# A change to a kernel

A Trainium2 kernel in raw Bass. Each change is traced through the code before it is run; then its result is given, and at the end why.

## The inputs

From the reference program:

~~~python
D_MODEL = 1024
BATCH = 1
SEQ = 256
DEPTH = 2
N_CONV_LAYERS = DEPTH // 2
N_ATTN_LAYERS = DEPTH - N_CONV_LAYERS
N_HEADS = 8
HEAD_DIM = D_MODEL // (2 * N_HEADS)
V_HEAD_DIM = 2 * HEAD_DIM
CONV_WIDTH = 31
FFN_CONV_WIDTH = 3
D_FF = ((8 * D_MODEL // 3 + 255) // 256) * 256
N_BUCKETS = 32
MAX_DISTANCE = 128
MAX_EXACT = N_BUCKETS // 2
Q_BLOCK = 128
EPS = 1e-6
N_MIXERS = 2
CHUNK = 64
RMS_EPS = 1e-6
RWKV_HEAD = 64
RWKV_HEADS = D_MODEL // RWKV_HEAD
DECAY_LORA = max(32, int(round(1.8 * D_MODEL ** 0.5 / 32)) * 32)
A_LORA = max(32, int(round(1.8 * D_MODEL ** 0.5 / 32)) * 32)
GATE_LORA = max(32, int(round(0.6 * D_MODEL ** 0.8 / 32)) * 32)
GN_EPS = 64e-5
N_SHIFT_MIX = 6
SGU_BLOCK = 128
D_SGU = D_MODEL
SGU_GROUPS = 8
SGU_GROUP_DIM = D_SGU // SGU_GROUPS
LN_EPS = 1e-5
D_FF_2 = -(-8 * D_MODEL // (3 * 256)) * 256
N_A = (DEPTH + 1) // N_MIXERS + (0 if N_MIXERS == 2 else 0)
N_B = DEPTH // N_MIXERS
_drawn_inputs = setup_inputs
def setup_inputs(seed=0):
    out = dict(first_inputs(seed))
    for name, value in second_inputs(seed + 1).items():
        if name != "x":
            out[name + "_2"] = value
    return out
def setup_inputs(seed=0):
    import zlib
    import numpy as np
    out = dict(_drawn_inputs(seed))
    spreads = {}
    factors = {'cm_b1': 2.966, 'rwkv_gn_b_2': 3.584, 'sgu_b_in_2': 4.847, 'sgu_ln_b_2': 8.0}
    for name, (base, spread) in spreads.items():
        noise = np.random.default_rng([zlib.crc32(name.encode()), seed]).standard_normal(out[name].shape)
        drawn = base * np.exp(spread * noise) if base else spread * noise
        out[name] = __import__('jax').numpy.asarray(drawn.astype(out[name].dtype))
    for name, factor in factors.items():
        out[name] = (out[name] * factor).astype(out[name].dtype)
    return out
~~~

## The kernel

This version passes the check below. Parts that the changes do not touch are left out, as marked.

~~~python
from contextlib import ExitStack
import math
import numpy as np
import concourse.bass as bass
from concourse import mybir
F32 = mybir.dt.float32
F32R = mybir.dt.float32r
ALU = mybir.AluOpType
ACT = mybir.ActivationFunctionType
AX_X = mybir.AxisListType.X
ds = bass.ds
P = 128
D = 1024
T = 256
# ... lines 15 to 18 left out
TURNS = 288
WAVES = TURNS // 2
WT = 3
HEADS = 8
HEAD_DIM = 64
# ... lines 24 to 30 left out
LORA = 64
# ... lines 32 to 55 left out
BESIDE_UNITS = {"conv_up": ([1, 1, 1, 1],) * 4, "conv_down": ([2, 1, 1, 0],) * 2, "ffn0_up": ([1, 0, 0, 0],) * (FC // 2),
                "ffn0_down": ([2, 1, 2, 0],) * 4, "att_v": ([1, 1, 1, 1],) * 2, "att_k": ([1, 1, 1, 0],) * 2,
                "att_q": ([1, 1, 1, 0],) * 2, "att_out": ([1, 1, 1, 0], [1, 1, 0, 0])}
LOOPED = "ffn0_up"
# ... lines 60 to 89 left out
COL = {}
# ... lines 91 to 97 left out
CCOL = {}
_at = 0
for _n, _c in CONSTS:
    CCOL[_n] = _at
    _at += _c
NCONST = _at
TABLES = [("of_taps", 2 * TURNS), ("to_waves", 2 * TURNS), ("from_waves", WT * T)]
for _n, _c in TABLES:
    CCOL[_n] = _at
# ... lines 107 to 109 left out
def constants():
# ... lines 111 to 123 left out
    put("eps", np.tile([[EPS, LN_EPS, GN_EPS]], (P, 1)))
# ... lines 125 to 132 left out
    for h in range(2):
        at = h * P + s
        half = np.concatenate([wave(np.cos, at), (-1.0) ** at, -wave(np.sin, at)[:, 1:]], 1)
        out[:, CCOL["to_waves"] + h * TURNS:CCOL["to_waves"] + (h + 1) * TURNS] = half
    at = np.arange(T)[:, None]
# ... lines 138 to 143 left out
def program(nc, w8, w11, wmod, par, con, xin, relb, crow, lora_in, lora_out, sgu_ws, sgu_bs, out):
    scratch = nc.dram_tensor("rel_bias_rows", (HEADS, 384), F32, kind="Internal").ap()
    with ExitStack() as ctx:
        used = {}
        def S(name):
            if name not in used:
                used[name] = ctx.enter_context(nc.semaphore(name))
            return used[name]
# ... lines 152 to 158 left out
        UW = KT_DOWN * P
# ... lines 160 to 164 left out
        X = fixed("X", [P, DC, T])
        par_sb = fixed("par_sb", [P, NPAR])
        con_sb = fixed("con_sb", [P, NCONST])
        root_at = top[0]
        root = fixed("root", [P, 2, T])
# ... lines 170 to 185 left out
        def at(place, name, shape, dt=F32, plus=0):
            return nc.alloc_sbuf_tensor_at(name, shape, dt, offset=arena + (int(place * F) + plus) // 32 * 32)
        Y = at(0, "Y", [P, DC, T])
        SQ = at(1, "SQ", [P, DC, T])
# ... lines 190 to 218 left out
        cL = at(5, "cL", [P, WT, T], F32R, plus=7680)
        wave_re = at(5, "wave_re", [P, TURNS], plus=10752)
        spectrum = at(5, "spectrum", [P, 2, WT * P], plus=11904)
        PH = at(5, "PH", [P, DC, T], F32R)
        PL = at(6, "PL", [P, DC, T], F32R)
        K = at(7, "K", [P, DC, T])
# ... lines 225 to 231 stand in the diff
        aT = at(3, "aT", [P, 2, T], plus=2048)
        O = at(4, "O", [P, HEADS, T])
        H = at(1, "H", [P, DC, T + 1])
        XX = at(0, "XX", [P, DC, T])
        RH2 = at(4, "RH2", [P, DC, T], F32R)
        RL2 = at(5, "RL2", [P, DC, T], F32R)
# ... lines 238 to 258 left out
        BLK, NB, MAT = 32, 4, 2 * RH
# ... lines 260 to 265 left out
        half = 2 * 4 * UW
        VR = nc.alloc_sbuf_tensor_at("VR", [P, 2, D], F32, offset=hi_at)
        Btok = nc.alloc_sbuf_tensor_at("Btok", [P, 2, D], F32, offset=lo_at)
        X32 = nc.alloc_sbuf_tensor_at("X32", [P, MAT, BLK], F32, offset=hi_at + half)
        X64 = (nc.alloc_sbuf_tensor_at("X64a", [P, RH, 2 * BLK], F32, offset=hi_at + half + 4096),
               at(1, "X64b", [P, RH, 2 * BLK], plus=4096))
        Zs = (nc.alloc_sbuf_tensor_at("Zs_a", [P, 2, 4, RN], F32, offset=hi_at + half + 8192),
              nc.alloc_sbuf_tensor_at("Zs_b", [P, 2, 4, RN], F32, offset=hi_at + half))
        Us = (nc.alloc_sbuf_tensor_at("Us_a", [P, 2, 4, RN], F32, offset=lo_at + half + 8192),
              nc.alloc_sbuf_tensor_at("Us_b", [P, 2, 4, RN], F32, offset=hi_at + half + 2048))
        apk = (nc.alloc_sbuf_tensor_at("apk_a", [P, 2, 4, 2 * P], F32, offset=lo_at + half),
# ... lines 277 to 287 left out
        ps01, ps23, ps45 = (ctx.enter_context(nc.psum_tensor(n, [P, 1024], F32)) for n in ("ps01", "ps23", "ps45"))
        PS = [x[:, 512 * n:512 * (n + 1)] for x in (ps01, ps23, ps45) for n in range(2)]
# ... lines 290 to 299 left out
        eps, ln_eps, gn_eps = (con_sb[:, CCOL["eps"] + n:CCOL["eps"] + n + 1] for n in range(3))
        ident, ones, heads_ones = const("ident"), const("ones"), const("heads")
# ... lines 302 to 388 left out
        def _(sp):
# ... lines 390 to 406 left out
            def distance_biases():
                sp.wait_ge(S("bias_rows"), 1)
                sp.dma_start(scratch, xt[0:HEADS].rearrange("p a t -> p (a t)")[:, 0:384]).then_inc(S("rows_stored"), 16)
# ... lines 410 to 412 left out
                sp.dma_start(biasrev[:], skewed).then_inc(S("bias_landed"), 16)
# ... lines 414 to 424 left out
            for m in range(MOD_START):
                load_mod(m, SLOT_OF[m])
                if m == 1:
                    sp.dma_start(con_sb[:, 0:EARLY], con[:, 0:EARLY]).then_inc(con_landed, 16)
# ... lines 429 to 431 left out
                if m == 9:
                    sp.dma_start(of_taps[:].rearrange("p a f -> p (a f)"),
                                 con[:, CCOL["of_taps"]:CCOL["of_taps"] + 2 * TURNS]).then_inc(S("filter_table"), 16)
# ... lines 435 to 437 left out
            def body(name, i):
                for r in range(SLOTS):
# ... lines 440 to 448 left out
                    if name == "conv_up" and isinstance(i, int) and i == 0 and r == SLOTS - 1:
                        sp.dma_start(tables[:], con[:, CCOL["to_waves"]:NTABLES]).then_inc(S("late_landed"), 16)
# ... lines 451 to 453 left out
            for name in NAMES:
                if name == "conv_down":
                    sp.dma_start(con_sb[:, EARLY:NCONST], con[:, EARLY:NCONST]).then_inc(S("late_landed"), 16)
# ... lines 457 to 461 left out
                else:
                    bodies(sp, name, lambda i, last: body(name, i), peel_first=True,
                           peel_all=(name in BESIDE_UNITS and name != LOOPED))
# ... lines 465 to 469 left out
        def _(pe):
# ... lines 471 to 553 left out
            def layer(name, oh, ol, between=None, peel_first=False, fresh=False, after_chunk=None, beside=0, amid=None,
                      peel_all=False, together=False):
                kt, start = TILES[name], START[name]
                down = kt == KT_DOWN
                def body(i, last):
                    both = together and isinstance(i, int) and i == 0
                    if both:
                        two_units(name, oh, ol, fresh, after_chunk, beside)
                        for r in range(2):
                            if between and start:
                                between(i, r)
                    for r in range(2 if both else 0, SLOTS):
                        u = start + 4 * i + r
                        k0 = kt * (r % 2) if down else 0
                        bank = PS[r - r % 2 if down else r]
                        pe.wait_ge(lo_made, u + 1)
                        if not (fresh and isinstance(i, int) and i == 0):
                            wait(pe, evac_done, u - 3)
                        elif r == 0:
                            pe.wait_ge(evac_done, start)
                        for k in range(kt):
                            if r == 0 or (down and r == 1):
                                pe.wait_ge(S("hidden_split") if down else operand_ready, ready_at[name] + k0 + k + 1)
                            w = slice(k * P, (k + 1) * P)
                            first = k == 0 and (not down or r % 2 == 0)
                            final = k == kt - 1 and (not down or r % 2 == 1)
                            pe.matmul(bank[:, 0:T], lo[:, r, w], oh[:, k0 + k], start=first, stop=False)
                            pe.matmul(bank[:, 0:T], hi[:, r, w], ol[:, k0 + k], start=False, stop=False)
                            ins = pe.matmul(bank[:, 0:T], hi[:, r, w], oh[:, k0 + k], start=False, stop=final)
                            if amid and k == kt // 2 - 1:
                                amid(i, r)
                            if after_chunk and isinstance(i, int) and i == 0 and r < 3:
                                after_chunk(r, k)
                            if beside and isinstance(i, int) and i == 0 and r == 0 and k < kt - 1:
                                keep_busy(1, 7, beside)
                        ins.then_inc(mm_done, 1)
                        if between:
                            between(i, r)
                bodies(pe, name, body, peel_first=together or peel_first, peel_all=peel_all)
# ... lines 593 to 596 left out
            def spread_inverse(key, x):
                pe.wait_ge(S("inverse_made"), INVERSES[key])
                for h in range(2):
                    ins = pe.matmul(SPREAD[:, x * T + h * P:x * T + (h + 1) * P], tok[:, x, 2 + h:3 + h].to_broadcast([P, P]),
                                    ident, start=True, stop=True)
# ... lines 602 to 623 left out
            def out_layer(name, oh, ol, n, then, between=None, after_chunk=None):
# ... lines 625 to 639 left out
                token_sums(0, SQ[:, DC - 1], False, True).then_inc(S("ystat_done"), 1)
# ... lines 641 to 661 left out
            layer("conv_up", OH, OL, between_conv_units, amid=amid_conv_unit, peel_all=True, together=True)
            def bias_rows(i, r):
                if i == 0 and r == 1:
                    pe.wait_ge(S("late_landed"), 64)
                    pe.matmul(PS[7][0:HEADS, 0:384], small[0:32, 16:24], con_sb[0:32, CCOL["bucket"]:CCOL["bucket"] + 384],
# ... lines 667 to 684 left out
            for c in range(DC):
                pe.wait_ge(S("centred_sq"), c + 1)
                ins = pe.matmul(PS[6][:, 0:T], ones, SQ[:, c], start=(c == 0), stop=(c == DC - 1))
# ... lines 688 to 698 left out
            def transposes(count, src, banks, base):
                for g in range(count):
                    if g >= len(banks):
                        pe.wait_ge(S("turned_copied"), base + g - len(banks) + 1)
                    for q in range(4):
                        ins = pe.transpose(PS[banks[g % len(banks)]][:, q * P:(q + 1) * P], src(g, q), ident)
                    ins.then_inc(S("turned"), 1)
            pe.wait_ge(evac_done, START["att_k"])
            transposes(4, lambda g, q: V[:, 4 * (g % 2) + q, (g // 2) * P:(g // 2 + 1) * P], (4, 5, 6, 7), 0)
            layer("att_q", PH, PL)
            pe.wait_ge(evac_done, START["att_out"])
            pe.wait_ge(S("turned_copied"), 4)
            pe.matmul(PS[5][:, 0:2], ones, small[:, 2:4], start=True, stop=True).then_inc(S("lam_sum"), 1)
            NA = 2 * HEADS
            def scores(n):
# ... lines 714 to 725 stand in the diff
            for n in range(NA + 2):
                if n + 1 < NA:
                    scores(n + 1)
                if 1 <= n <= NA:
                    m = n - 1
                    pe.wait_ge(S("att_probs"), m + 1)
                    if m == 1:
                        pe.wait_ge(S("lam_ready"), 1)
                    wait(pe, S("aT_copied"), m - 1)
                    for kb in range(m % 2 + 1):
                        ins = pe.transpose(PS[4 + m % 2][:, kb * P:(kb + 1) * P], aa[:, m % 2, kb * P:(kb + 1) * P], ident)
                    ins.then_inc(S("aT_done"), 1)
                if n >= 2:
                    m = n - 2
                    pe.wait_ge(S("aT_copied"), m + 1)
                    wait(pe, S("o_copied"), m - 1)
                    for kb in range(m % 2 + 1):
                        ins = pe.matmul(PS[6 + m % 2][:, 0:P], VT[:, kb, (m // 2) * P:(m // 2 + 1) * P],
                                        aT[:, m % 2, kb * P:(kb + 1) * P], start=(kb == 0), stop=(kb == m % 2))
                    ins.then_inc(S("pv_done"), 1)
            for c in range(HEADS):
                pe.wait_ge(S("osq_ready"), c + 1)
                w = CCOL["whole_row"] + 7 - c
                ins = pe.matmul(PS[0][0:HEADS, 0:T], con_sb[:, w:w + HEADS], SQ[:, c], start=(c == 0), stop=(c == HEADS - 1))
            ins.then_inc(S("ostat_done"), 1)
            keep_busy(4, 7)
            pe.wait_ge(S("oinv_ready"), 1)
            for c in range(HEADS):
                wait(pe, S("o_normed"), c - 2)
                pe.matmul(PS[5 + c % 3][:, 0:T], ident[:, c:c + 1].to_broadcast([P, P]), inv[:, 0],
                          start=True, stop=True).then_inc(S("o_spread"), 1)
            out_layer("att_out", OH, OL, 2, 6)
            norm(3, 7)
# ... lines 759 to 767 left out
            def half_sums(dst, src, c):
                w = CCOL["half_row"] + 14 - 2 * c
                return pe.matmul(dst, con_sb[:, w:w + RH], src, start=(c == 0), stop=(c == DC - 1))
            def spread_halves(dst, head_rows, rows, c):
                return pe.matmul(dst, head_rows[:, c * P:(c + 1) * P], rows, start=True, stop=True)
            def kk_sum(c):
                pe.wait_ge(S("kksq_ready"), c + 1)
                half_sums(PS[4][0:RH, 0:T], (root, inv)[c % 2][:, 0], c).then_inc(S("kk_summed"), 1)
# ... lines 776 to 797 left out
            for j in range(3 * DC):
                bank = PS[5 + j % 3]
                wait(pe, S("lora2_used"), j - 2)
                if j < 2 * DC:
                    c, b = j // 2, j % 2
                    rows = slice(LORA * b, LORA * (b + 1))
                    pe.wait_ge(S("lora1_used"), b + 1)
                    ins = pe.matmul(bank[:, 0:T], l2[rows, 0, c * P:(c + 1) * P], root[rows, 0], start=True, stop=True)
                else:
                    c = j - 2 * DC
                    pe.wait_ge(S("lora1_used"), 4)
                    pe.matmul(bank[:, 0:T], l2[:, 1, c * P:(c + 1) * P], root[:, 1], start=True, stop=False)
# ... lines 810 to 820 left out
            def diagonal_products(half_of):
                for odd in range(2):
                    wait(pe, S("dg_made"), 4 * half_of + 2 * odd)
                    for q in range(4):
                        for j in range(NB):
                            for tb, b in ((0, 2 * half_of + odd), (1, 2 * half_of + 1 - odd)):
                                rows, c, blk = rows_of(b), 4 * half_of + q, slice(BLK * j, BLK * (j + 1))
# ... lines 828 to 866 left out
            def gram(tb, g, qs, even_k, odd_k, even_b, odd_b):
                to = (g, even_k, even_b), (g + 1, odd_k, odd_b)
                for q in qs:
                    n = q - qs[0]
                    for b, pk, pb in to:
                        rows, tok, c = rows_of(b), slice(tb * P, (tb + 1) * P), 4 * (b // 2) + q
                        pe.matmul(PS[pk[n // 2]][:, (n % 2) * T:(n % 2 + 1) * T], Kt_[rows, c, tok],
                                  AR[rows, c, tb].rearrange("p a t -> p (a t)"), start=True, stop=True)
                    for b, pk, pb in to:
                        rows, tok, c = rows_of(b), slice(tb * P, (tb + 1) * P), 4 * (b // 2) + q
# ... lines 877 to 1076 left out
        def _(act):
            def weights_hi(name, i, r, kt):
# ... lines 1079 to 1082 left out
                act.activation(hi[:, s, 0:kt * P], raw[:, s, 0:kt * P], ACT.Copy).then_inc(hi_made, 1)
# ... lines 1084 to 1086 left out
            def layer(name, evacuate, peel_first=False, hold=False, peel_all=False, made=0, third=False):
                start, kt, nxt = START[name], TILES[name], next_tiles(name)
                def body(i, last):
                    for r in range(SLOTS):
                        if isinstance(i, int) and i == 0 and r < made:
                            pass
                        elif not (last and r >= LEAD):
                            weights_hi(name, i, r, kt)
                        elif nxt and not hold:
                            weights_hi(name, i, r, nxt)
                        if third and last and r == SLOTS - 1:
                            weights_hi(name, i, SLOTS, nxt)
                        evacuate(i, r, start + 4 * i + r)
                bodies(act, name, body, peel_first=peel_first or start == 0 or made > 0, peel_last=(nxt != kt or start == 0 or third),
                       peel_all=peel_all)
            def copy_out(dst, func=ACT.Copy, b=None, scale=1.0):
                def evacuate(i, r, u):
                    act.wait_ge(mm_done, u + 1)
                    c = 4 * i + r
                    o = dst[:].rearrange("p c t -> p (c t)")[:, ds(T * c, T)]
                    if b is None:
                        ins = act.activation(o, PS[r][:, 0:T], func, scale=scale)
                    else:
                        ins = act.activation(o, PS[r][:, 0:T], func, bias=par_sb[:, ds(COL[b[0]] + b[1] + c, 1)])
                    ins.then_inc(evac_done, 1)
                return evacuate
# ... lines 1113 to 1137 left out
            def take_root(dst, sums, mean, e, summed, count, done):
                act.wait_ge(summed, count)
                act.activation(dst, sums, ACT.Sqrt, scale=mean, bias=e).then_inc(done, 1)
            def scaled_hi(n, gain):
                for c in range(0, DC, 2):
                    for k in (c, c + 1):
                        wait_x(act, n - 1, k)
                        act.activation(OH[:, k], X[:, k], ACT.Copy, scale=gain(k)).then_inc(S("oh_ready"), 1)
# ... lines 1146 to 1150 left out
            def x_root(n):
                for c in range(0, DC, 2):
                    if n:
                        wait_x(act, n - 1, c + 1)
                    act.activation(SQ[:, c:c + 2], X[:, c:c + 2], ACT.Square).then_inc(S("xsq_ready"), 2)
# ... lines 1156 to 1172 left out
            def conv_ffn_up(name, l):
                def evacuate(i, r, u):
# ... lines 1175 to 1180 left out
                    act.activation(tmp[:, kind, q], PS[r][:, 0:T], ACT.Identity, scale=flatpar[:, ds(w, 1)],
                                   bias=flatpar[:, ds(b, 1)]).then_inc(S("tap2_made"), 1)
# ... lines 1183 to 1199 left out
            act.activation(cond[:], ps23[:], ACT.Silu).then_inc(S("cond_ready"), 1)
# ... lines 1201 to 1205 left out
            act.activation(tapsT[0:TAPS].rearrange("p c n -> p (c n)"), ps01[0:TAPS], ACT.Copy).then_inc(S("dft_hi"), 1)
            act.preload_act_table(ACT.Sigmoid)
            for c in range(DC):
                act.wait_ge(S("dft_summed"), SUMMED["filter", c])
                both = (ps01 if c % 2 else ps23)[:].rearrange("p (a n) -> p a n", a=2)[:, :, 0:TURNS]
                act.activation(filters[:, c], both, ACT.Copy).then_inc(S("dft_hi"), 1)
                if c in (1, 2):
                    act.wait_ge(raw_landed[c - 1], 16)
                    act.activation(hi[:, c - 1, 0:KT * P], raw[:, c - 1, 0:KT * P], ACT.Copy).then_inc(hi_made, 1)
            norm(0, [(OH, 0, 0)])
            def gated_hi(c):
# ... lines 1217 to 1219 left out
                act.activation(utH[:, c % 2].rearrange("p h n -> p (h n)"), PS[4][:, 0:T], ACT.Copy).then_inc(S("dft_hi"), 1)
# ... lines 1221 to 1226 left out
            def conv_out(c):
                act.wait_ge(S("dft_summed"), SUMMED["from", c])
                act.activation(cv[:, c], PS[7][:, 0:T], ACT.Identity, bias=col("cm_dwb", c)).then_inc(S("cv_ready"), 1)
            def conv_up(i, r, u):
# ... lines 1231 to 1239 left out
                act.activation(tmp[:, 0, r // 2], PS[r][:, 0:T], ACT.Sigmoid,
                               bias=par_sb[:, ds(COL["cm_b1"] + DC + c, 1)]).then_inc(S("glu_gate"), 1)
                if c == 0:
                    act.wait_ge(S("late_landed"), 32)
                    act.activation(dH[:].rearrange("p h f -> p (h f)"), tables[:, 0:2 * TURNS], ACT.Copy).then_inc(S("dft_hi"), 1)
                if c == 1:
                    act.activation(cH[:].rearrange("p k t -> p (k t)"), tables[:, 2 * TURNS:], ACT.Copy).then_inc(S("dft_hi"), 1)
                if c >= 2:
                    conv_out(c - 2)
            layer("conv_up", conv_up, peel_all=True)
# ... lines 1250 to 1255 left out
            for c in range(DC):
                act.wait_ge(S("centred"), c + 1)
                act.activation(SQ[:, c], cv[:, c], ACT.Square).then_inc(S("centred_sq"), 1)
            take_root(root[:, 0], PS[6][:, 0:T], 1 / D, eps, S("channel_var"), 1, S("stage_root"))
            act.preload_act_table(ACT.Silu)
            for c in range(DC + 1):
                if c < DC:
                    act.wait_ge(S("cv_scaled"), c + 1)
                    act.activation(Y[:, c], cv[:, c], ACT.Silu, bias=col("cm_ln_b", c)).then_inc(S("cv_silu"), 1)
                if c:
                    act.wait_ge(S("cv_silu"), c)
                    act.activation(OH[:, c - 1], Y[:, c - 1], ACT.Copy).then_inc(S("oh_ready"), 1)
# ... lines 1268 to 1280 left out
            def query_hi(c):
                act.wait_ge(S("ht_ready"), 2 * DC + c + 1)
                act.activation(PH[:, c], HT[:, c], ACT.Identity, bias=mods[:, 48 + c:49 + c]).then_inc(S("oh_ready"), 1)
            def queries_hi(i, r, u):
                if 4 * i + r:
                    query_hi(4 * i + r - 1)
# ... lines 1287 to 1293 stand in the diff
            for n in range(NA + 2):
                if n < NA:
                    nk, s = P * (n % 2 + 1), n % 2
# ... lines 1297 to 1303 stand in the diff
                    m = n - 1
                    nk = P * (m % 2 + 1)
                    act.wait_ge(S("aT_done"), m + 1)
                    wait(act, S("pv_done"), m - 1)
                    act.activation(aT[:, m % 2, 0:nk], PS[4 + m % 2][:, 0:nk], ACT.Copy).then_inc(S("aT_copied"), 1)
                if n >= 2:
                    m = n - 2
                    act.wait_ge(S("pv_done"), m + 1)
                    act.activation(O[:, m // 2, (m % 2) * P:(m % 2 + 1) * P], PS[6 + m % 2][:, 0:P], ACT.Copy
                                   ).then_inc(S("o_copied"), 1)
                    if m % 2:
                        act.wait_ge(S("o_copied"), m + 1)
                        act.activation(SQ[:, m // 2], O[:, m // 2], ACT.Square).then_inc(S("osq_ready"), 1)
            take_root(root[0:HEADS, 0], PS[0][0:HEADS, 0:T], 1 / P, eps[0:HEADS], S("ostat_done"), 1, S("stage_root"))
            for c in range(DC):
                act.wait_ge(S("o_normed"), c + 1)
                act.activation(OH[:, c], O[:, c], ACT.Copy).then_inc(S("oh_ready"), 1)
            layer("att_out", with_square(2, False, own_gain(2)))
            residual(2)
            early_weights("att_out", 2)
            norm(3, [(OH, 48 + 24, 3 * DC)])
            conv_ffn_up("ffn1_up", 1)
            layer("ffn1_down", with_square(3, True, own_gain(3)))
# ... lines 1327 to 1329 left out
            def mixed_hi(n, dst, chunks):
                for c in chunks:
                    act.wait_ge(S("xt_ready"), DC * n + c + 1)
                    act.activation(dst[:, c], xt[:, c % 4], ACT.Copy).then_inc(S("xh_ready"), 1)
            mixed_hi(0, OH, range(DC))
            def keys_out(i, r, u):
# ... lines 1336 to 1338 left out
                act.activation((root, inv)[k % 2][:, 0], PS[r][:, 0:T], ACT.Square, scale=col("k_k", k)
                               ).then_inc(S("kksq_ready"), 1)
                act.activation(K_[:, k], PS[r][:, 0:T], ACT.Copy).then_inc(evac_done, 1)
# ... lines 1342 to 1346 left out
            act.activation(root[0:LORA, 0], PS[0][0:LORA, 0:T], ACT.Tanh).then_inc(S("lora1_used"), 1)
            act.wait_ge(S("lora1_done"), 2)
            act.activation(root[LORA:P, 0], PS[1][LORA:P, 0:T], ACT.Copy).then_inc(S("lora1_used"), 1)
# ... lines 1350 to 1352 left out
            act.activation(root[:, 1], PS[2][:, 0:T], ACT.Sigmoid).then_inc(S("lora1_used"), 1)
            act.wait_ge(S("lora1_done"), 4)
            act.activation(inv[:, 0], PS[3][:, 0:T], ACT.Sigmoid).then_inc(S("lora1_used"), 1)
            for j in range(3 * DC):
                act.wait_ge(S("lora2_done"), j + 1)
                src = PS[5 + j % 3][:, 0:T]
                if j == 2 * DC:
                    act.activation(inv[0:RH, 1], PS[4][0:RH, 0:T], ACT.Sqrt).then_inc(S("stage_root"), 1)
                    act.preload_act_table(ACT.Exp)
                if j >= 2 * DC:
                    ins = act.activation(G_[:, j - 2 * DC], src, ACT.Copy)
                elif j % 2 == 0:
                    ins = act.activation(W_[:, j // 2], src, ACT.Sigmoid, bias=col("w0", j // 2))
                else:
                    ins = act.activation(A_[:, j // 2], src, ACT.Sigmoid, bias=col("a0", j // 2))
                ins.then_inc(S("lora2_used"), 1)
            def decays(i, r, u):
                k = 4 * i + r
                if k < 2:
                    for g in (2 * k, 2 * k + 1):
                        act.wait_ge(S("cum_ready"), g + 1)
                        act.activation(E1[:, 4 * g:4 * g + 4], cum[:, 4 * g:4 * g + 4], ACT.Exp, scale=-KAPPA
                                       ).then_inc(S("e1_ready"), 1)
                        act.wait_ge(S("e1_ready"), g + 1)
                        act.activation(E2[:, 4 * g:4 * g + 4], cum[:, 4 * g:4 * g + 4], ACT.Exp, scale=KAPPA
# ... lines 1378 to 1387 left out
            def at_copy(n):
                act.wait_ge(S("at_done"), n + 1)
                act.activation(flat(AT[:, 4 * n:4 * n + 4]), PS[6 + n % 2][:, :], ACT.Copy).then_inc(S("at_copied"), 1)
# ... lines 1391 to 1399 left out
            for g in range(8):
                act.wait_ge(S("rwt_done"), g + 1)
                dst = (VR if g < 4 else Btok)[:, (g % 4) // 2, (g % 2) * 512:(g % 2 + 1) * 512]
                act.activation(dst, PS[g % 4][:, :], ACT.Copy).then_inc(S("rwt_copied"), 1)
            def blocks_of(bank, rows, width):
                return bank[rows, :].rearrange("p (n w) -> p n w", w=width)
            def place_diagonal(b):
                rows = slice(BLK * b, BLK * (b + 1))
                act.activation(TT[rows, :, rows], TTd[rows], ACT.Copy).then_inc(S("diag_placed"), 1)
            act.wait_ge(S("tm_made"), 1)
            act.activation(Tm[BLK:2 * BLK, :, BLK:], Tm[BLK:2 * BLK, :, 0:BLK], ACT.Copy).then_inc(S("level_by_act"), 1)
# ... lines 1411 to 1445 left out
            def y_copy(k):
                tb, g = PAIRS[k]
                act.wait_ge(S("yc_done"), k + 1)
                act.activation(Yc[:, 2 * g:2 * g + 4, tb * P:(tb + 1) * P],
                               bank_of(k)[:, :].rearrange("p (q t) -> p q t", q=4), ACT.Copy).then_inc(S("yc_copied"), 1)
# ... lines 1451 to 1455 left out
            for c in range(4):
                act.activation(G2[:, c], G_[:, c], ACT.Copy, scale=col("gn_w", c)).then_inc(S("g_scaled"), 1)
            z_copy(2)
            for c in range(4, DC):
                act.activation(G2[:, c], G_[:, c], ACT.Copy, scale=col("gn_w", c)).then_inc(S("g_scaled"), 1)
# ... lines 1461 to 1471 left out
            for p in range(DC // 2):
                act.wait_ge(S("yg_ready"), p + 1)
                act.activation(OH[:, 2 * p:2 * p + 2], Yc[:, 2 * p:2 * p + 2], ACT.Copy).then_inc(S("oh_ready"), 2)
# ... lines 1475 to 1495 left out
            def gate_norm(i, r, u):
                k = 4 * i + r
                gelu_out(Us_, DC, k)
                if k in (1, 2):
                    for c in range(4 * (k - 1), 4 * (k - 1) + 4):
                        act.wait_ge(S("centred"), DC + c + 1)
                        act.activation(SQ[:, c], Vs_[:, c], ACT.Square).then_inc(S("centred_sq"), 1)
                if k == 3:
                    take_root(tok[:, 0, 0:2], token_sum[:, :, 0], 1 / D, ln_eps, S("channel_var"), 2, S("stage_root"))
                if k in (4, 5):
                    for c in range(4 * (k - 4), 4 * (k - 4) + 4):
                        act.wait_ge(S("v_scaled"), c + 1)
                        act.activation(Vs_[:, c], Vs_[:, c], ACT.Identity, bias=col("sgu_ln_b", c)).then_inc(S("vn_ready"), 1)
                if k == 6:
                    for g in range(4):
                        act.wait_ge(S("turned"), g + 7)
                        act.activation(VNT[:, g // 2, 4 * (g % 2):4 * (g % 2) + 4].rearrange("p g c -> p (g c)"),
                                       PS[4 + g][:, :], ACT.Copy).then_inc(S("turned_copied"), 1)
            layer("sgu_u", gate_norm, peel_first=True, peel_all=True)
            for c in range(DC):
                act.wait_ge(S("us_ready"), c + 1)
                act.activation(OH[:, c], Us_[:, c], ACT.Copy).then_inc(S("oh_ready"), 1)
# ... lines 1518 to 1525 left out
        def _(dve):
            chain = Chain(dve, S("dve_chain"))
            stt = dve.scalar_tensor_tensor
# ... lines 1529 to 1540 left out
            def layer(name, evacuate=None, peel_all=False, peel_first=False, hold=False, ahead=None, made=0, last_riders=True, third=False):
                start, kt, nxt = START[name], TILES[name], next_tiles(name)
                def body(i, last):
                    for r in range(SLOTS):
                        if ahead:
                            ahead(i, r)
                        if isinstance(i, int) and i == 0 and r < made:
                            pass
                        elif not (last and r >= LEAD):
                            weights_lo(name, i, r, kt)
                        elif nxt and not hold:
                            weights_lo(name, i, r, nxt)
                        if third and last and r == SLOTS - 1:
                            weights_lo(name, i, SLOTS, nxt)
                        if evacuate:
                            evacuate(i, r, start + 4 * i + r)
                        for m, s, landed in riders(name, i, r) if last_riders or not (last and r == SLOTS - 1) else ():
                            mod_unit(m, s, landed)
                if peel_all:
                    for i in range(COUNT[name] // SLOTS):
                        body(i, i == COUNT[name] // SLOTS - 1)
                else:
                    bodies(dve, name, body, peel_first=peel_first or made > 0, peel_last=(nxt != kt or third))
# ... lines 1564 to 1571 left out
            def residual(n, next_gain=None):
                token_inverse(0, S("yroot_ready"), n + 1)
                wait_spread(("y", n))
                def scale(c, m=2):
# ... lines 1576 to 1750 left out
            def rows_out(i, r, u):
                if 4 * i + r == 2:
                    dve.wait_ge(S("rows_done"), 1)
                    dve.tensor_tensor(xt[0:HEADS].rearrange("p a t -> p (a t)")[:, 0:384], PS[7][0:HEADS, 0:384],
                                      con_sb[0:HEADS, CCOL["future"]:CCOL["future"] + 384], ALU.add).then_inc(S("bias_rows"), 1)
# ... lines 1756 to 1766 left out
            def conv_ffn_up(name, l):
                units0 = 2 * FC * l
                def evacuate(i, r, u):
# ... lines 1770 to 1774 left out
                    stt(out=t[:, 1:], in0=PS[r][:, 0:T - 1], scalar=par_sb[:, ds(w + 2 * FC, 1)], in1=t[:, 1:],
                        op0=ALU.mult, op1=ALU.add).then_inc(S("tap1_made"), 1)
                    dve.wait_ge(S("tap1_made"), unit + 1)
                    stt(out=t[:, 2:], in0=PS[r][:, 0:T - 2], scalar=par_sb[:, ds(w, 1)], in1=t[:, 2:],
# ... lines 1779 to 1803 left out
            layer("ffn0_down", peel_all=True)
# ... lines 1805 to 1807 left out
            def normed_out(dst, k):
                dve.wait_ge(mm_done, START["att_v" if dst is V else "att_k"] + k + 1)
# ... lines 1810 to 1817 left out
            layer("att_v", values_out, peel_all=True)
            def queries_input(i, r, u):
                c = 4 * i + r
                normed_out(K, c)
                stt(out=HT[:, c], in0=X[:, c], scalar=ngain[:, 2, c:c + 1], in1=inv[:, 1], op0=ALU.mult, op1=ALU.mult
# ... lines 1823 to 1825 left out
            layer("att_k", queries_input, peel_all=True)
            for c in (DC - 2, DC - 1):
                low_part(HT, PH, PL, c, 48)
            for g in range(4):
                dve.wait_ge(S("turned"), g + 1)
                dve.tensor_copy(VT[:, g // 2, (g % 2) * 512:(g % 2 + 1) * 512], PS[4 + g][:, :]
# ... lines 1832 to 1839 stand in the diff
            dve.tensor_scalar(small[:, 7:8], small[:, 6:7], -LAMBDA_INIT, None, ALU.add).then_inc(S("lam_ready"), 1)
            dve.wait_ge(S("lam_ready"), 1)
            neg_lam = small[:, 7:8]
            NA = 2 * HEADS
            rs = small[:, 24:28]
            for n in range(NA + 1):
                if n < NA:
                    h, qb, s = n // 2, n % 2, n % 2
                    nk = P * (qb + 1)
# ... lines 1849 to 1855 stand in the diff
                    nk = P * (s + 1)
                    dve.wait_ge(S("att_exp"), 2 * m + 2)
                    chain.link(dve.reciprocal(rs[:, 2 * s:2 * s + 2], small[:, 12 + 2 * s:14 + 2 * s]))
                    wait(dve, S("aT_done"), m - 1)
                    chain.link(dve.tensor_scalar(aa[:, s, 0:nk], pr[:, s, 1, 0:nk], rs[:, 2 * s + 1:2 * s + 2], neg_lam,
# ... lines 1861 to 1866 stand in the diff
            gate_gain(2, 5 * DC)
            scale_gain(3, 6 * DC)
            dve.wait_ge(S("stage_root"), 2)
            dve.reciprocal(inv[0:HEADS, 0], root[0:HEADS, 0]).then_inc(S("oinv_ready"), 1)
            for c in range(DC + 2):
                if c < DC:
                    dve.wait_ge(S("o_spread"), c + 1)
                    stt(out=O[:, c], in0=O[:, c], scalar=small[:, 0:1], in1=PS[5 + c % 3][:, 0:T], op0=ALU.mult, op1=ALU.mult
# ... lines 1875 to 1877 left out
            layer("att_out", peel_all=True)
# ... lines 1879 to 1889 left out
            def mixed(dst, j, c, sem):
                stt(out=dst, in0=XX[:, c], scalar=col("mix", DC * j + c), in1=H[:, c, 1:], op0=ALU.mult, op1=ALU.add
# ... lines 1892 to 1895 left out
            def mixed_lo(n, h, l, c):
                dve.wait_ge(S("xh_ready"), DC * n + c + 1)
                dve.tensor_tensor(l[:, c], xt[:, c % 4], h[:, c].bitcast(F32), ALU.subtract).then_inc(operand_ready, 1)
            wait_spread(("x", 4))
            for p in range(DC // 2 + 1):
                c = 2 * p
                if c < DC:
                    for k in (c, c + 1):
                        stt(out=H[:, k, 1:], in0=X[:, k], scalar=col("norm_g2", k), in1=spread(1), op0=ALU.mult, op1=ALU.mult
# ... lines 1905 to 1908 left out
                    dve.tensor_tensor(XX[:, c:c + 2], H[:, c:c + 2, 0:T], H[:, c:c + 2, 1:], ALU.subtract
# ... lines 1910 to 1952 left out
            dve.wait_ge(S("stage_root"), 3)
# ... lines 1954 to 2034 left out
            both = con_sb[:, CCOL["before"]:CCOL["before"] + 2 * P].unsqueeze(1).to_broadcast([P, 2, 2 * P])
# ... lines 2036 to 2046 left out
            def half_masks(h):
                for b in range(2):
# ... lines 2049 to 2052 left out
                    dve.tensor_tensor(apb[0][:, b, two], PS[5 + 2 * b][:, 0:T].rearrange("p (q t) -> p q t", q=2),
                                      const("upto").unsqueeze(1).to_broadcast([P, 2, P]), ALU.mult).then_inc(S("apb_made"), 1)
            def state_out(k):
# ... lines 2056 to 2058 left out
                for b in (g, g + 1):
                    rows, first = rows_of(b), head(b, 0)
# ... lines 2061 to 2067 left out
            def level_copy(to, bank, rows, width):
                dve.tensor_copy(to, blocks_of(bank, rows, width)).then_inc(S("level_by_dve"), 1)
# ... lines 2070 to 2110 left out
            for g in range(4):
                dve.wait_ge(S("gnsum_done"), g + 1)
                y = Yc[:, 2 * g:2 * g + 2].rearrange("p c t -> p (c t)")
                stt(out=y, in0=PS[g][:, :], scalar=-1 / RN, in1=y, op0=ALU.mult, op1=ALU.add).then_inc(S("gn_centred"), 1)
# ... lines 2115 to 2122 left out
            dve.wait_ge(S("stage_root"), 4)
            dve.reciprocal(products[0:RH], root[0:RH, 0]).then_inc(S("gninv_ready"), 1)
# ... lines 2125 to 2158 left out
            for g in range(2):
                dve.wait_ge(S("turned"), g + 5)
# ... lines 2161 to 2181 left out
            for g in range(DC):
                dve.wait_ge(S("spatial_done"), g + 1)
                t = xt[:, g % 2].rearrange("p (n i) -> p n i", n=2)
                dve.tensor_tensor(t, PS[6 + g % 2][:, 0:T].rearrange("p (n i) -> p n i", n=2),
                                  bsb[:, g].unsqueeze(1).to_broadcast([P, 2, P]), ALU.add).then_inc(S("sgu_used"), 1)
# ... lines 2187 to 2197 left out
        def _(pool):
            def add_up(n):
                for c in range(1, DC - 1):
                    pool.wait_ge(S("ysq_ready"), DC * n + c + 1)
                    wait(pool, S("sq_added"), (DC - 2) * (n - 1) + c - 1)
                    pool.tensor_tensor(SQ[:, 0], SQ[:, 0], SQ[:, c], ALU.add).then_inc(S("sq_added"), 1)
# ... lines 2204 to 2222 left out
            def make_head_rows(dst):
                n = dst.shape[0]
                pool.tensor_copy(dst.rearrange("p (h i) -> p h i", h=RH),
                                 ident[0:n, 0:RH].unsqueeze(2).to_broadcast([n, RH, RN])).then_inc(S("head_rows_made"), 1)
# ... lines 2227 to 2320 left out
~~~

## The check

Each version is built for the chip and then run in the instruction-level simulator with its race detector on. The run must end, and the outputs must be finite and agree with the reference within bounds. A version can fail by a data race, a semaphore race, a deadlock, NaN or inf, wrong values, a read of memory that it has not written, or a refusal by the build. The simulator fills memory that was never written with NaN and refuses most reads of bytes that still belong to an earlier tile.

## Change 1, to the kernel above

~~~diff
--- before.py
+++ after.py
@@ -225,7 +225,9 @@
         Q = at(8, "Q", [P, DC, T])
         V = at(9, "V", [P, DC, T])
         VT = at(10, "VT", [P, 2, D])
-        bias = at(11, "bias", [P, HEADS, T])
+        bias = at(11, "bias", [P, HEADS, T], F32R)
+        bias_lo = at(9, "bias_lo", [P, HEADS, T], F32R)
+        identR = at(2, "identR", [P, P], F32R)
         biasrev = at(12, "biasrev", [P, HEADS, T])
         pr = at(2, "pr", [P, 2, 2, T], plus=4096)
         aa = at(3, "aa", [P, 2, T])
@@ -714,12 +716,15 @@
                 h, qb = n // 2, n % 2
                 nk = P * (qb + 1)
                 wait(pe, S("att_exp"), 2 * n - 2)
+                if h == HEADS // 2 and qb == 0:
+                    pe.wait_ge(S("att_scaled"), 2)
+                for c in range(2):
+                    for part in (bias, bias_lo):
+                        pe.matmul(PS[2 * (n % 2) + c][:, 0:T], identR[:], part[:, h], start=(part is bias), stop=False)
                 for c in range(2):
                     rows = slice(HEAD_DIM * c, HEAD_DIM * (c + 1))
-                    pe.matmul(PS[2 * (n % 2) + c][:, 0:nk], Q[rows, h, qb * P:(qb + 1) * P], K[rows, h, 0:nk],
-                              start=True, stop=False)
-                for c in range(2):
-                    ins = pe.matmul(PS[2 * (n % 2) + c][:, 0:nk], ident, bias[:, h, T - nk:T], start=False, stop=True)
+                    ins = pe.matmul(PS[2 * (n % 2) + c][:, T - nk:T], Q[rows, h, qb * P:(qb + 1) * P], K[rows, h, 0:nk],
+                                    start=False, stop=True)
                 ins.then_inc(S("att_scores"), 1)
             pe.wait_ge(S("att_scaled"), 1)
             scores(0)
@@ -1287,7 +1292,15 @@
             layer("att_k", queries_hi, peel_first=True)
             query_hi(DC - 1)
             act.wait_ge(evac_done, START["att_q"])
-            layer("att_q", copy_out(Q, scale=-HEAD_DIM ** -0.5))
+            queries_out = copy_out(Q, scale=-HEAD_DIM ** -0.5)
+            def queries_and_biases(i, r, u):
+                queries_out(i, r, u)
+                if 4 * i + r == 5:
+                    act.wait_ge(S("bias_landed"), 16)
+                    act.wait_ge(S("turned"), 4)
+                    act.activation(identR[:], ident, ACT.Copy).then_inc(S("bias_hi"), 1)
+                    act.activation(bias[:], biasrev[:, :, ::-1], ACT.Copy, scale=-1.0).then_inc(S("bias_hi"), 1)
+            layer("att_q", queries_and_biases, peel_all=True)
             act.wait_ge(S("lam_sum"), 1)
             act.activation(small[:, 4:6], PS[5][:, 0:2], ACT.Exp).then_inc(S("lam_exp"), 1)
             NA = 2 * HEADS
@@ -1297,7 +1310,7 @@
                     act.wait_ge(S("att_negmax"), n + 1)
                     wait(act, S("att_probs"), n - 1)
                     for c in range(2):
-                        act.activation(pr[:, s, c, 0:nk], PS[2 * s + c][:, 0:nk], ACT.Exp, scale=-1.0,
+                        act.activation(pr[:, s, c, 0:nk], PS[2 * s + c][:, T - nk:T], ACT.Exp, scale=-1.0,
                                        bias=small[:, 8 + 2 * s + c:9 + 2 * s + c],
                                        accum_out=small[:, 12 + 2 * s + c:13 + 2 * s + c]).then_inc(S("att_exp"), 1)
                 if 1 <= n <= NA:
@@ -1832,8 +1845,12 @@
                                 ).then_inc(S("turned_copied"), 1)
             def turn_bias(i, r, u):
                 if 4 * i + r == COUNT["att_q"] - 1:
-                    dve.wait_ge(S("bias_landed"), 16)
-                    dve.tensor_scalar(bias[:], biasrev[:, :, ::-1], -1.0, None, ALU.mult).then_inc(S("att_scaled"), 1)
+                    bias_rest(0)
+            def bias_rest(half):
+                four = slice(HEADS // 2 * half, HEADS // 2 * (half + 1))
+                dve.wait_ge(S("bias_hi"), 2)
+                stt(out=bias_lo[:, four], in0=biasrev[:, four, ::-1], scalar=-1.0, in1=bias[:, four].bitcast(F32),
+                    op0=ALU.mult, op1=ALU.subtract).then_inc(S("att_scaled"), 1)
             layer("att_q", turn_bias, peel_all=True)
             dve.wait_ge(S("lam_exp"), 1)
             chain.link(dve.tensor_tensor(small[:, 6:7], small[:, 5:6], small[:, 4:5], ALU.subtract))
@@ -1849,7 +1866,7 @@
                     wait(dve, S("att_exp"), 2 * n - 2)
                     dve.wait_ge(S("att_scores"), n + 1)
                     dve.tensor_reduce(small[:, 8 + 2 * s:10 + 2 * s],
-                                      (ps01, ps23)[s][:, :].rearrange("p (c n) -> p c n", c=2)[:, :, 0:nk], AX_X, ALU.min
+                                      (ps01, ps23)[s][:, :].rearrange("p (c n) -> p c n", c=2)[:, :, T - nk:T], AX_X, ALU.min
                                       ).then_inc(S("att_negmax"), 1)
                 if n >= 1:
                     m, s = n - 1, (n - 1) % 2
@@ -1861,6 +1878,8 @@
                                                  ALU.mult, ALU.mult))
                     stt(out=aa[:, s, 0:nk], in0=pr[:, s, 0, 0:nk], scalar=rs[:, 2 * s:2 * s + 1], in1=aa[:, s, 0:nk],
                         op0=ALU.mult, op1=ALU.add).then_inc(S("att_probs"), 1)
+                if n == 2:
+                    bias_rest(1)
             chain.link(dve.tensor_scalar(small[:, 0:1], col("subln_g"), 1.0 - LAMBDA_INIT, None, ALU.mult))
             for name in ("att_v", "att_k", "att_q"):
                 next_modulation(name)
~~~

### Trace

1. The hunks, in order.
- Allocation: `bias` (place 11) becomes F32R; new `bias_lo` at place 9 (8192 bytes a partition) and `identR` at place 2 (512 bytes).
- PE `scores`: waits `att_scaled` 2 at h=4; two F32R bias matmuls per bank over columns 0:256 come first, then the QK matmul over columns `T - nk:T`.
- ACT `att_q`: peeled, and at unit 5 writes `identR` and `bias`, with new semaphore `bias_hi`.
- ACT exp: reads columns `T - nk:T`.
- DVE `turn_bias`: now calls `bias_rest(0)`, which writes heads 0 to 3 of `bias_lo`.
- DVE reduce: the column shift.
- DVE attention loop: `bias_rest(1)` after n=2.

2. Does `bias_lo` land on bytes still in use? `V` starts at the same place 9, with the same [P, 8, 256] extent. The printed readers of `V` are the four groups of PE transposes, each ending in `.then_inc(S("turned"), 1)`. DVE itself waits `S("turned"), g + 1` for g=0..3 before `att_q`, so all four groups have finished before its write. ACT waits `turned` 4 as well. `VT` at place 10 is a copy and is not touched. Closed for `V`.

3. `identR` takes bytes 0 to 511 of place 2. `pr` starts at `plus=4096` and is 2*2*256*4 = 4096 bytes, so the two are disjoint; `aa` and `aT` lie in place 3. Other tenants of place 2 are left out, as are the homes of `xt`, `HT`, `OH` and the modulation slots. An ordering can still be formed for the likely ones. ACT at unit 5 has passed `act.wait_ge(mm_done, u + 1)`. PE reached that point only after `operand_ready` for all k of `att_q`, hence after the `low_part` reads of `HT`, and after the `att_v` and `att_k` matmuls. If `xt` were there, its rows are stored by a DMA ahead of the `biasrev` load; ACT waits `bias_landed` 16, and the lines between the two DMAs are left out. No printed line shows a conflict.

4. Who writes each operand before PE reads it? `identR` and `bias` are ACT writes that raise `bias_hi` to 1 and 2. DVE waits `bias_hi` 2, computes the residual, then raises `att_scaled` to 1. PE executes `pe.wait_ge(S("att_scaled"), 1)` before `scores(0)`. So PE at n=0 sees `identR`, all of `bias`, and `bias_lo` heads 0 to 3. Two ACT increments feed one semaphore, but both come from one FIFO engine and the only wait is for the total, so no other increment can meet it.

5. The second half: n=8 is the first with h=4 and qb=0, and PE waits `att_scaled` 2. h=4, qb=1 (n=9) follows on the same queue and needs no wait. The write covers heads 4 to 7, bytes 4096 to 8191 of `bias_lo`, while PE reads heads 0 to 3: disjoint. Both increments of `att_scaled` that are printed come from DVE in order, so value 1 can only mean the first half.

6. Can that wait deadlock? `scores(8)` is issued at PE loop n=7. DVE reaches `bias_rest(1)` after its iteration n=2, which needs `att_scores` 3 (from `scores(2)`, issued at PE n=1), exps through m=1, and `aT_done` waits only for small m. None of these depends on `scores(8)`. Closed.

7. Can the `att_q` waits deadlock? ACT at unit 5 waits `mm_done` START+6, `bias_landed` and `turned` 4. The transposes stand before `layer("att_q", PH, PL)` on PE, so `turned` is already 4. `bias_landed` derives from `rows_out` in an earlier layer. DVE stops at unit 7 for `bias_hi` 2; inside its body `weights_lo` for that unit comes before `evacuate`, and weights for units up to 5 were made earlier, so PE can produce the six units ACT needs. ACT then continues to units 6 and 7. No cycle.

8. Does peeling alter ACT's index arithmetic? `4 * i + r == 5` needs integer i; `peel_all=True` supplies i=0 and 1 with r=0..3, so it is true once, at i=1, r=1. `copy_out` computes `c = 4 * i + r` and works with integers. `layer` on ACT already accepts the argument, as the `conv_up` call shows.

9. PSUM bits at n=0: nk=128, banks 0 and 1. The `bias` matmul has `start=True` on columns 0:256, clearing the bank's bits and setting those columns. `bias_lo` adds there. QK adds on columns 128:256 with `start=False`, so it lands on written columns. Columns 0:128 never receive a `stop=True`. The Trainium skill's page on PSUM says `last_mm` behaves as 0x0 with no observable effect; those columns are never read, and n=2 begins again with a start in the same bank. At n=1, nk=256 and every column is stopped. At n=15, banks 2 and 3 behave as at n=1.

10. Two groups open at once? Order is bank 0 hi, bank 0 lo, bank 1 hi, bank 1 lo, then QK in bank 0 and bank 1. Each bank holds one group, so no start clears another's bits. The increment is on the last QK; the TensorE page states that MATMULs complete in program order, so bank 0 is done too.

11. Reuse of banks: `wait(pe, S("att_exp"), 2 * n - 2)` covers the exps of n-2, each of which waited for the DVE minimum. For n=0 and 1, `evac_done` START["att_out"] was awaited, so banks 0 to 3 have been emptied. The new bias matmuls stand after this wait. Closed.

12. Column alignment: previously column j held key j plus `bias[T - nk + j]`. Now column `T - nk + j` holds `bias[T - nk + j]` plus key j. The DVE minimum and the ACT exp both take `T - nk:T`; `pr` keeps 0:nk. For nk=128 that is 128:256 throughout. The old and new values match.

13. Arithmetic: `bias` is the rounded negated reverse of `biasrev`; `bias_lo` is (-1 * biasrev reversed) minus `bias.bitcast(F32)`, the rounding remainder. Multiplying by 1.0 and adding both parts restores the bias closely. The mask constant is left out, but it already passed through a matmul with zeros in `ident`, which an infinite value would have turned into NaN.

14. Legality: both bias operands are F32R, stationary 128 by 128, moving 256 columns, output 256 fp32 in one bank. ACT writes F32R with `ACT.Copy` elsewhere (`OH`), and a scale on Copy appears in `scaled_hi`. The reversed step on an ACT input is new; SBUF operands are step/count pairs, and DVE used the same view. The `stt` has both SBUF inputs starting at partition 0, so no quadrant mismatch arises.

15. Lifetimes afterwards: `biasrev` is now read at DVE n=2, and `bias`, `bias_lo` and `identR` until `scores(15)`. The printed writers in that span are `pr`, `aa`, `aT`, `O`, `SQ` (places 2 upper, 3, 4, 1), none of them at 9, 11, 12 or the low part of 2. `OH` is written after `o_normed`, which follows all scores.

16. No fault is found. The riskiest new access is `identR` in place 2, whose full list of tenants is left out; next is `bias_lo` over `V`, closed by the `turned` waits. The forecast is a pass, with remaining doubt on unseen tenants and on the unstopped columns of banks 0 and 1.

Verdict before the run: it passes the check (chance of passing: 79 in 100).

### Result

The version passed the check. It also gave the right result on a Trainium2 chip.

## Why change 1 passed

A near version failed with a data race:

~~~text
PsumBankConflict: PSUM bank conflict (core 0): PE WRITE(ps01) and the earlier PE WRITE(ps01) both use PSUM bank 0, partitions 0-31, and nothing orders them: the earlier instruction is PE instruction #3083 and engine PE is only synchronized with PE instructions through #3079. PSUM collision: two Tensor Engine matmuls from different row tiles (stationary operands at SBUF partitions 0 and 64, tiling mode 64x128) write the same PSUM bank quadrant (partitions 0-127 and 0-127) without ordering. The PE array runs different row tiles of one tiling mode concurrently; on trn2 this is NRT error 1004 (PSUM_COLLISION) at 4 or more fp32 columns per matmul and silently wrong sums at 1-2 columns.
[cut]
~~~

From that version to this one (the hunks that bear on the fault; 2 others are left out):

~~~diff
--- before.py
+++ after.py
@@ -719,17 +719,12 @@
                 if h == HEADS // 2 and qb == 0:
                     pe.wait_ge(S("att_scaled"), 2)
-                both = PS[2 * (n % 2)][:, 0:2 * nk].rearrange("p (c k) -> p c k", c=2)
-                for part in (bias, bias_lo):
-                    pe.matmul(both, identR[:], part[:, h, T - nk:T].unsqueeze(1).to_broadcast([P, 2, nk]),
-                              start=(part is bias), stop=False)
+                for c in range(2):
+                    for part in (bias, bias_lo):
+                        pe.matmul(PS[2 * (n % 2) + c][:, 0:T], identR[:], part[:, h], start=(part is bias), stop=False)
                 for c in range(2):
                     rows = slice(HEAD_DIM * c, HEAD_DIM * (c + 1))
-                    ins = pe.matmul(PS[2 * (n % 2)][:, c * nk:(c + 1) * nk], Q[rows, h, qb * P:(qb + 1) * P], K[rows, h, 0:nk],
+                    ins = pe.matmul(PS[2 * (n % 2) + c][:, T - nk:T], Q[rows, h, qb * P:(qb + 1) * P], K[rows, h, 0:nk],
                                     start=False, stop=True)
                 ins.then_inc(S("att_scores"), 1)
-            def head_sum(c):
-                pe.wait_ge(S("osq_ready"), c + 1)
-                w = CCOL["whole_row"] + 7 - c
-                return pe.matmul(PS[1][0:HEADS, 0:T], con_sb[:, w:w + HEADS], SQ[:, c], start=(c == 0), stop=(c == HEADS - 1))
             pe.wait_ge(S("att_scaled"), 1)
             scores(0)
@@ -1314,5 +1311,5 @@
                     wait(act, S("att_probs"), n - 1)
                     for c in range(2):
-                        act.activation(pr[:, s, c, 0:nk], PS[2 * s][:, c * nk:(c + 1) * nk], ACT.Exp, scale=-1.0,
+                        act.activation(pr[:, s, c, 0:nk], PS[2 * s + c][:, T - nk:T], ACT.Exp, scale=-1.0,
                                        bias=small[:, 8 + 2 * s + c:9 + 2 * s + c],
                                        accum_out=small[:, 12 + 2 * s + c:13 + 2 * s + c]).then_inc(S("att_exp"), 1)
@@ -1870,5 +1867,5 @@
                     dve.wait_ge(S("att_scores"), n + 1)
                     dve.tensor_reduce(small[:, 8 + 2 * s:10 + 2 * s],
-                                      PS[2 * s][:, 0:2 * nk].rearrange("p (c n) -> p c n", c=2), AX_X, ALU.min
+                                      (ps01, ps23)[s][:, :].rearrange("p (c n) -> p c n", c=2)[:, :, T - nk:T], AX_X, ALU.min
                                       ).then_inc(S("att_negmax"), 1)
                 if n >= 1:
~~~

The tightest place is the pair of QK matmuls in `scores`. `rows = slice(HEAD_DIM * c, HEAD_DIM * (c + 1))` starts the stationary operand `Q` at partition 0 for c=0 and at 64 for c=1: two row tiles of one tiling mode, with no wait between them.

The line that keeps them safe writes to `PS[2 * (n % 2) + c][:, T - nk:T]`. Each `PS` entry is 512 fp32 columns, one 2 KiB bank, so even n uses banks 0 and 1 and odd n uses 2 and 3.

The near version wrote both products into `PS[2 * (n % 2)][:, c * nk:(c + 1) * nk]`: disjoint columns, but one bank. Its message names this: both writes in bank 0 of `ps01`, stationary operands at partitions 0 and 64, mode 64x128. The pair is likely the c=0 and c=1 QK matmuls of an even n.

The deciding rule is in the message and the PSUM page: different row tiles of one tiling mode must not write one bank and quadrant without ordering, whatever their columns. The kernel before the change already had one bank for each c.

Within each bank, the hi bias matmul starts the whole 256 columns, and the lo part and QK accumulate onto columns already written.

The trace in hindsight. The forecast was right. The deciding bank layout appears in step 10, "Each bank holds one group", but only to settle which start clears which bits. That Q and K at partitions 0 and 64 form concurrent row tiles was not tested, and step 16 ranks `identR` as the riskiest access instead. Step 15's list of printed writers leaves out `small`, whose place is not printed; 

Step 3 rests on left-out tenants of place 2, and step 14 on the dtype of `OH`, whose declaration is left out. Recounts hold: 8192 bytes for `bias_lo`, 4096 for `pr`, `scores(8)` issued at PE n=7.

The result settles the doubts about unseen tenants and about columns 0:128 without `stop=True` at even n: the simulator passed them, and the chip run gave the right result.

To carry over. When a change moves matmul outputs between PSUM banks, list the start partition and tiling mode of each stationary operand: products of one tiling mode from partitions 0 and 64 with no ordering between them need separate banks or quadrants, and disjoint columns do not suffice.
